# LayerNorm scale of the conformer convolution: the inverse square root moved from the scalar engine to a power on the Pool engine, with one activation table kept for the Silu section

A Trainium2 kernel in raw Bass, reviewed for correctness before it was run.

## The reference

~~~python
import jax, jax.numpy as jnp
from jax import lax
import numpy as np
D_MODEL = 1024
BATCH = 1
SEQ = 512
DEPTH = 2
DEC_BATCH = 8
DEC_SEQ = 8
PAST_LEN = 512
PAGE_SIZE = 128
N_HEADS = 16
HEAD_DIM = D_MODEL // N_HEADS
N_A_LAYERS = DEPTH // 2
N_B_LAYERS = DEPTH - N_A_LAYERS
CONV_A_WIDTH = 31
FFN_CONV_WIDTH = 3
D_FF = ((8 * D_MODEL // 3 + 255) // 256) * 256
Q_BLOCK = 128
EPS = 1e-6
SB_BIAS_INIT = -7.0
kernel_name = 'yoco_conformer_stickbreak_decoder_step'
def rmsnorm(x, g):
    xf = x.astype(jnp.float32)
    y = xf * lax.rsqrt(jnp.mean(xf * xf, axis=-1, keepdims=True) + EPS)
    return (y * g.astype(jnp.float32)).astype(x.dtype)
def layernorm(x, g, b):
    xf = x.astype(jnp.float32)
    mu = jnp.mean(xf, axis=-1, keepdims=True)
    var = jnp.mean(jnp.square(xf - mu), axis=-1, keepdims=True)
    y = (xf - mu) * lax.rsqrt(var + EPS)
    return (y * g.astype(jnp.float32) + b.astype(jnp.float32)).astype(x.dtype)
def modulated_rmsnorm(x, g, shift, scale):
    return rmsnorm(x, g) * (1 + scale[:, None, :]) + shift[:, None, :]
def causal_depthwise_conv(x, buf, w, b):
    width, ch = w.shape
    xp = jnp.concatenate([buf.astype(x.dtype), x], axis=1)
    y = lax.conv_general_dilated(xp, w[:, None, :].astype(x.dtype), window_strides=(1,), padding='VALID',
                                 dimension_numbers=('NWC', 'WIO', 'NWC'), feature_group_count=ch)
    return y + b, xp[:, -(width - 1):, :]
def conformer_conv(h, buf, w_in, w_dw, b_dw, ln_g, ln_b, w_out):
    a, gate = jnp.split(h @ w_in, 2, axis=-1)
    u = a * jax.nn.sigmoid(gate)
    u, tail = causal_depthwise_conv(u, buf, w_dw, b_dw)
    u = layernorm(u, ln_g, ln_b)
    return jax.nn.silu(u) @ w_out, tail
def conv_ffn(h, buf, w_up, w_dw, b_dw, w_down):
    g, val = jnp.split(h @ w_up, 2, axis=-1)
    g, tail = causal_depthwise_conv(g, buf, w_dw, b_dw)
    return (jax.nn.gelu(g) * val) @ w_down, tail
def _sb_block(q, k, v, bias, q_pos, k_pos):
    z = jnp.einsum('bqhd,bkhd->bhqk', q, k).astype(jnp.float32) * (HEAD_DIM ** -0.5)
    z = z + bias.astype(jnp.float32)[None, :, None, None]
    causal = k_pos[None, :] < q_pos[:, None]
    log_1m = jnp.where(causal, jax.nn.log_sigmoid(-z), 0.0)
    suffix = lax.cumsum(log_1m, axis=3, reverse=True) - log_1m
    att = jnp.where(causal, jnp.exp(jax.nn.log_sigmoid(z) + suffix), 0.0)
    return jnp.einsum('bhqk,bkhd->bqhd', att.astype(v.dtype), v)
def stick_breaking_attention(q, k, v, bias, q_offset):
    t_q = q.shape[1]
    outs = []
    for start in range(0, t_q, Q_BLOCK):
        end = min(start + Q_BLOCK, t_q)
        k_end = q_offset + end
        q_pos = q_offset + jnp.arange(start, end)
        k_pos = jnp.arange(k_end)
        outs.append(_sb_block(q[:, start:end], k[:, :k_end], v[:, :k_end], bias, q_pos, k_pos))
    return jnp.concatenate(outs, axis=1)
def trunk(x, c, conv_a_buf, ffn_buf, past_k, past_v, q_offset,
          w_ada, b_ada, g_pre_mix, g_post_mix, g_pre_ffn, g_post_ffn,
          w_a_in, w_a_dw, b_a_dw, ln_a_g, ln_a_b, w_a_out,
          g_kv, w_kv, w_q, w_o, b_sb, w_ffn_up, w_ffn_dw, b_ffn_dw, w_ffn_down):
    bsz, t_new, _ = x.shape
    mod = jnp.einsum('bd,lde->lbe', jax.nn.silu(c), w_ada) + b_ada[:, None, :]
    conv_tails, ffn_tails = [], []
    k_all = v_all = k_new = v_new = None
    for l in range(DEPTH):
        shift_m, scale_m, gate_m, shift_f, scale_f, gate_f = jnp.split(mod[l], 6, axis=-1)
        h = modulated_rmsnorm(x, g_pre_mix[l], shift_m, scale_m)
        if l < N_A_LAYERS:
            y, tail = conformer_conv(h, conv_a_buf[l], w_a_in[l], w_a_dw[l], b_a_dw[l],
                                     ln_a_g[l], ln_a_b[l], w_a_out[l])
            conv_tails.append(tail)
        else:
            j = l - N_A_LAYERS
            q = (h @ w_q[j]).reshape(bsz, t_new, N_HEADS, HEAD_DIM)
            o = stick_breaking_attention(q, k_all, v_all, b_sb[j], q_offset)
            y = o.reshape(bsz, t_new, N_HEADS * HEAD_DIM) @ w_o[j]
        x = x + gate_m[:, None, :] * rmsnorm(y, g_post_mix[l])
        h = modulated_rmsnorm(x, g_pre_ffn[l], shift_f, scale_f)
        y, tail = conv_ffn(h, ffn_buf[l], w_ffn_up[l], w_ffn_dw[l], b_ffn_dw[l], w_ffn_down[l])
        ffn_tails.append(tail)
        x = x + gate_f[:, None, :] * rmsnorm(y, g_post_ffn[l])
        if l == N_A_LAYERS - 1:
            k_flat, v_flat = jnp.split(rmsnorm(x, g_kv) @ w_kv, 2, axis=-1)
            k_new = k_flat.reshape(bsz, t_new, N_HEADS, HEAD_DIM)
            v_new = v_flat.reshape(bsz, t_new, N_HEADS, HEAD_DIM)
            if past_k is None:
                k_all, v_all = k_new, v_new
            else:
                k_all = jnp.concatenate([past_k.astype(k_new.dtype), k_new], axis=1)
                v_all = jnp.concatenate([past_v.astype(v_new.dtype), v_new], axis=1)
    return x, jnp.stack(conv_tails), jnp.stack(ffn_tails), k_new, v_new
def setup_inputs(seed: int = 0) -> dict:
    key = jax.random.key(seed)
    ks = iter(jax.random.split(key, 40))
    def nrm(shape, scale):
        return jax.random.normal(next(ks), shape, jnp.float32) * scale
    def gain(shape):
        return 1.0 + nrm(shape, 0.05)
    n_pages = PAST_LEN // PAGE_SIZE
    n_used = DEC_BATCH * n_pages
    n_phys = n_used + n_used // 4
    page_table = jax.random.permutation(next(ks), n_phys)[:n_used].reshape(DEC_BATCH, n_pages).astype(jnp.int32)
    hd = N_HEADS * HEAD_DIM
    return {
        'x_prompt': nrm((BATCH, SEQ, D_MODEL), 1.0),
        'x_sample': nrm((DEC_BATCH, DEC_SEQ, D_MODEL), 1.0),
        'c_prompt': nrm((BATCH, D_MODEL), 1.0),
        'c_sample': nrm((DEC_BATCH, D_MODEL), 1.0),
        'state_conv_a': nrm((N_A_LAYERS, DEC_BATCH, CONV_A_WIDTH - 1, D_MODEL), 0.5),
        'state_ffn_conv': nrm((DEPTH, DEC_BATCH, FFN_CONV_WIDTH - 1, D_FF), 1.0),
        'cache_k': nrm((n_phys, PAGE_SIZE, N_HEADS, HEAD_DIM), 1.0),
        'cache_v': nrm((n_phys, PAGE_SIZE, N_HEADS, HEAD_DIM), 1.0),
        'page_table': page_table,
        'w_ada': nrm((DEPTH, D_MODEL, 6 * D_MODEL), D_MODEL ** -0.5),
        'b_ada': nrm((DEPTH, 6 * D_MODEL), 0.02),
        'g_pre_mix': gain((DEPTH, D_MODEL)),
        'g_post_mix': gain((DEPTH, D_MODEL)),
        'g_pre_ffn': gain((DEPTH, D_MODEL)),
        'g_post_ffn': gain((DEPTH, D_MODEL)),
        'w_a_in': nrm((N_A_LAYERS, D_MODEL, 2 * D_MODEL), D_MODEL ** -0.5),
        'w_a_dw': nrm((N_A_LAYERS, CONV_A_WIDTH, D_MODEL), CONV_A_WIDTH ** -0.5),
        'b_a_dw': nrm((N_A_LAYERS, D_MODEL), 0.02),
        'ln_a_g': gain((N_A_LAYERS, D_MODEL)),
        'ln_a_b': nrm((N_A_LAYERS, D_MODEL), 0.02),
        'w_a_out': nrm((N_A_LAYERS, D_MODEL, D_MODEL), D_MODEL ** -0.5),
        'g_kv': gain((D_MODEL,)),
        'w_kv': nrm((D_MODEL, 2 * hd), D_MODEL ** -0.5),
        'w_q': nrm((N_B_LAYERS, D_MODEL, hd), 0.5 * D_MODEL ** -0.5),
        'w_o': nrm((N_B_LAYERS, hd, D_MODEL), hd ** -0.5),
        'b_sb': SB_BIAS_INIT + nrm((N_B_LAYERS, N_HEADS), 0.1),
        'w_ffn_up': nrm((DEPTH, D_MODEL, 2 * D_FF), D_MODEL ** -0.5),
        'w_ffn_dw': nrm((DEPTH, FFN_CONV_WIDTH, D_FF), FFN_CONV_WIDTH ** -0.5),
        'b_ffn_dw': nrm((DEPTH, D_FF), 0.02),
        'w_ffn_down': nrm((DEPTH, D_FF, D_MODEL), D_FF ** -0.5),
    }
def reference(x_prompt, x_sample, c_prompt, c_sample, state_conv_a, state_ffn_conv, cache_k, cache_v, page_table,
              w_ada, b_ada, g_pre_mix, g_post_mix, g_pre_ffn, g_post_ffn,
              w_a_in, w_a_dw, b_a_dw, ln_a_g, ln_a_b, w_a_out,
              g_kv, w_kv, w_q, w_o, b_sb, w_ffn_up, w_ffn_dw, b_ffn_dw, w_ffn_down):
    n_prompt = x_prompt.shape[0]
    conv_a_zero = jnp.zeros((N_A_LAYERS, n_prompt, CONV_A_WIDTH - 1, D_MODEL), x_prompt.dtype)
    ffn_zero = jnp.zeros((DEPTH, n_prompt, FFN_CONV_WIDTH - 1, D_FF), x_prompt.dtype)
    y_prompt, conv_a_prompt, ffn_conv_prompt, k_prompt, v_prompt = trunk(
        x_prompt, c_prompt, conv_a_zero, ffn_zero, None, None, 0,
        w_ada, b_ada, g_pre_mix, g_post_mix, g_pre_ffn, g_post_ffn,
        w_a_in, w_a_dw, b_a_dw, ln_a_g, ln_a_b, w_a_out,
        g_kv, w_kv, w_q, w_o, b_sb, w_ffn_up, w_ffn_dw, b_ffn_dw, w_ffn_down)
    n_seq, n_pages = page_table.shape
    past_len = n_pages * PAGE_SIZE
    past_k = cache_k[page_table].reshape(n_seq, past_len, N_HEADS, HEAD_DIM)
    past_v = cache_v[page_table].reshape(n_seq, past_len, N_HEADS, HEAD_DIM)
    y_sample, conv_a_sample, ffn_conv_sample, k_sample, v_sample = trunk(
        x_sample, c_sample, state_conv_a, state_ffn_conv, past_k, past_v, past_len,
        w_ada, b_ada, g_pre_mix, g_post_mix, g_pre_ffn, g_post_ffn,
        w_a_in, w_a_dw, b_a_dw, ln_a_g, ln_a_b, w_a_out,
        g_kv, w_kv, w_q, w_o, b_sb, w_ffn_up, w_ffn_dw, b_ffn_dw, w_ffn_down)
    return (y_prompt, y_sample, conv_a_prompt, conv_a_sample, ffn_conv_prompt, ffn_conv_sample,
            k_prompt, v_prompt, k_sample, v_sample)
_drawn_inputs = setup_inputs
def setup_inputs(seed=0):
    import zlib
    import numpy as np
    out = dict(_drawn_inputs(seed))
    spreads = {}
    factors = {'ln_a_b': 3.499, 'b_ffn_dw': 5.696}
    for name, (base, spread) in spreads.items():
        noise = np.random.default_rng([zlib.crc32(name.encode()), seed]).standard_normal(out[name].shape)
        drawn = base * np.exp(spread * noise) if base else spread * noise
        out[name] = __import__('jax').numpy.asarray(drawn.astype(out[name].dtype))
    for name, factor in factors.items():
        out[name] = (out[name] * factor).astype(out[name].dtype)
    return out
~~~

## The kernel before

This version passed the check below.

Parts that the change does not touch are left out, as marked.

~~~python
from collections import namedtuple
from contextlib import ExitStack
import numpy as np
import concourse.bass as bass
from concourse import mybir
F32 = mybir.dt.float32
F32R = mybir.dt.float32r
BF16 = mybir.dt.bfloat16
I32 = mybir.dt.int32
ALU = mybir.AluOpType
ACT = mybir.ActivationFunctionType
P = 128
D = 1024
C = D // P
TP = 512
NS, TS = 8, 8
TT = TP + NS * TS
HALF = TT // 2
HP = TP - HALF
NB = 1 + NS
DEPTH = 2
FF = 2816
FC = FF // P
FH = FC // 2
HEADS, HD = 16, 64
PAIRS = HEADS // 2
WA = 31
WF = 3
PAGE = 128
PAGES = 4
N_PHYS = 40
MODS = 6 * C
EPS = 1e-6
KEY_COLS = TP + (TP - 128) + 128 + (TP - 256)
EXP_CAP = float(np.exp(40.0))
LN_EXP = "natural_log_exp_and_others"
SIGMOID = "sigmoid_and_others"
PAR = {}
_at = 0
for _name, _n in (("g_pre_mix", 2 * C), ("g_post_mix", 2 * C), ("g_pre_ffn", 2 * C), ("g_post_ffn", 2 * C),
                  ("b_a_dw", C), ("ln_a_g", C), ("ln_a_b", C), ("g_kv", C), ("w_a_dw", C * WA),
                  ("b_ffn_dw", 2 * FC), ("w_ffn_dw", 2 * FC * WF), ("b_ada", 2 * MODS)):
    PAR[_name] = _at
    _at += _n
N_PAR = _at
ADA_TILES = 4
GROUP = ADA_TILES * 4
GROUPS = DEPTH * MODS // GROUP
PIECES = 2 * C
ADA_RING = 4
QUARTERS = 4
FIRST_CHUNKS = [q + C // 2 * j for q in range(QUARTERS) for j in range(2)]
HN = 3
CONSTS = 21
FIRST_CONSTS = 13
X_LOADS = 4
RING = 3
PE_TAPS = [0] * (C - 1) + [15]
POOL_TAPS = [9] * (C - 1) + [6]
DVE_TAPS = [WA - n - m for n, m in zip(PE_TAPS, POOL_TAPS)]
PRODS = 4
POOL_DONE = [sum(n - 1 for n in POOL_TAPS[:i]) for i in range(C + 1)]
PROD_READ = [POOL_DONE[i] + max(n, 1) for i in range(C) for n in range(POOL_TAPS[i])]
DIAG_TILE = 10
EARLY_TAPS = [20, 18, 16, 13, 12, 10, 3, 0]
SEQ_STEPS = 11
TURNS_FROM = [1] * (C - 1) + [3]
DVE_STEPS = [n + 1 for n in DVE_TAPS[:-1]] + [DVE_TAPS[-1] + 2]
TAP_DONE = [sum(DVE_STEPS[:i + 1]) for i in range(C)]
LATE_SUM = 2
MEANS_AHEAD = 5
PE_SUMS = [sum(n > 0 for n in PE_TAPS[:i + 1]) for i in range(C)]
DIAGS = [sum(PE_TAPS[:i + 1]) for i in range(C)]
BEFORE_BLOCK = [0] * 2 + [4] * 12 + [0] * 2
GROUP_END = {5: 1, 9: 2, 13: 3}
LATE_PIECES = PIECES * 4
OWN_TILE = range(LATE_PIECES + ADA_RING, LATE_PIECES + ADA_RING + 7)
AGAIN_AT = ((4608, 3), (9216, 4), (13312, 5), (23040, 7), (27648, 7), (32768, 7))
OWN_AGAIN = range(OWN_TILE.stop + ADA_RING, OWN_TILE.stop + ADA_RING + 6)
RING_PIECES = [n for n in range(PIECES, PIECES * GROUPS) if n not in OWN_TILE and n not in OWN_AGAIN]
RING_AT = {n: r for r, n in enumerate(RING_PIECES)}
# ... lines 82 to 108 left out
BLOCKS = _blocks_in_order()
FIRST, FINAL = {}, {}
# ... lines 111 to 115 left out
V_EARLY = 4
# ... lines 117 to 139 left out
LOAD, LOAD_FIRST, SLOT, PRIOR = _loads()
LOADS = len(LOAD_FIRST)
NEXT_LOADS = {p: [n for n in range(LOADS) if PRIOR[n] == p] for p in PRIOR if p >= 0}
O_LOAD = LOAD[O0]
KEY_SLOT_LOAD, LATE_LOAD = O_LOAD + 1, O_LOAD + 2
RING_SLOT = list(SLOT)
# ... lines 146 to 177 left out
BANK, FREE, DRAINED = _banks()
NORM_STEPS = [(0, n, None) for n in FIRST_CHUNKS]
# ... lines 180 to 184 left out
STEP = {key: o for o, key in enumerate(NORM_STEPS)}
NORM_OF = {"a_in": 0, "a_out": 1, "k": 3, "q": 4}
SHIFT = {0: (0, 0), 2: (0, 3 * C), 4: (1, 0), 5: (1, 3 * C)}
X_STAT_CHUNKS = 5
Chain = namedtuple("Chain", "r half norm ended y_stat scale square add x_stat norm_from tight")
def _chain(r, half, norm, phase, layer, tight):
    ended = FINAL[phase, layer, half]
# ... lines 192 to 198 left out
NORM_EVERY = 2
CHAINS = [_chain(0, 0, 2, "a_out", 0, True), _chain(0, 1, 2, "a_out", 0, False)._replace(y_stat=0),
# ... lines 201 to 203 left out
N_CHAINS = len(CHAINS)
SUM_PAIRS = 2
SUM_BANKS = (6, 7, 4, BANK[-3])
STATS = [(c, what) for c, ch in enumerate(CHAINS) for what in (("y", "x") if ch.norm is not None else ("y",))]
STAT_AT = {key: n for n, key in enumerate(STATS)}
SILU_AT = {2: (0,), 3: (1,), 4: (2, 3), 5: (4, 5), 6: (6, 7, 8)}
RS_OF = {(ch.norm, ch.half): STAT_AT[c, "x"] + 1 for c, ch in enumerate(CHAINS) if ch.norm is not None}
RS_OF.update({(4, h): RS_OF[3, h] for h in range(2)})
EDGES = [layer * (2 + 2 * FC) + 2 + (2 * i + 2 if h else 0) for layer in range(DEPTH) for h in range(2) for i in range(FC)]
LAST_DOWN = {(0, 1): FINAL["down", 0, 0], (1, 0): FINAL["down", 0, 1], (1, 1): FINAL["down", 1, 0]}
# ... lines 214 to 225 left out
def query_steps(b):
# ... lines 227 to 234 left out
    return made, split
def half_cols(h):
    return h * HALF, (h + 1) * HALF
def prompt_cols(h):
    return h * HALF, min((h + 1) * HALF, TP)
def trunk_kernel(nc, x_in, c_in, par_in, b_sb_in, w_ada, w_k8, w_down, state_a, state_f,
                 cache_kt, cache_v, page_table, y_out, conv_a_p, conv_a_s, ffn_tails, k_out, v_out):
    with ExitStack() as ctx:
# ... lines 243 to 257 left out
        def sem(name):
            return ctx.enter_context(nc.semaphore(name))
# ... lines 260 to 262 left out
        w_off = cursor[0]
        w_hi = [place(f"w_hi{s}", [P, FH * P], F32R) for s in range(RING)]
        w_lo = [place(f"w_lo{s}", [P, FH * P], F32R) for s in range(RING)]
        h_off = cursor[0]
        h_hi = place("h_hi", [P, C, TT], F32R)
        h_lo = place("h_lo", [P, C, TT], F32R)
        par = place("par", [P, N_PAR])
        bsb = place("bsb", [P, HEADS])
        bsb_sel = place("bsb_sel", [P, HEADS])
        bsb_row = place("bsb_row", [P, 1])
        one_row = place("one_row", [1, 64])
        mod = place("mod", [P, DEPTH, MODS, NB])
        a_mod = [place(f"a_mod{j}", [P, C, NB]) for j in range(2)]
        g_mod = [place(f"g_mod{j}", [P, C, NB]) for j in range(2)]
        mean_w = place("mean_w", [P, P])
        tri_r = place("tri_r", [P, P], F32R)
        neg_ones_r = place("neg_ones_r", [P, P], F32R)
        ident = place("ident", [P, P], BF16)
        mask = place("mask", [P, P], BF16)
        mask_new = place("mask_new", [P, NS * TS], BF16)
        eps_col = place("eps_col", [P, 1])
        rs = place("rs", [P, TT])
        pages = place("pages", [1, NS * PAGES], I32)
        four_diag = place("four_diag", [P, ADA_TILES, NB])
        y_off = cursor[0]
        y = place("y", [P, C, TT])
        tri_at = [y_off, y_off + C * TT * 4]
        tri_f = place("tri_f", [P, P], at=tri_at)
        neg_ones_f = place("neg_ones_f", [P, P], at=tri_at)
        q_t = place("q_t", [P, PAIRS, TT], at=[y_off, y_off + C * TT * 4])
        wide = region(2 * FC * HALF * 4)
        at = wide()
        for n in range(RING, C + 1):
            w_hi.append(place(f"w_hi{n}", [P, C * P], F32R, at=at))
            w_lo.append(place(f"w_lo{n}", [P, C * P], F32R, at=at))
        act_hi = place("act_hi", [P, FC, HALF], F32R, at := wide())
        act_lo = place("act_lo", [P, FC, HALF], F32R, at)
        u_p = place("u_p", [P, C, WA - 1 + TP], at=(at := wide()))
        diag = place("diag", [P, DIAG_TILE, P], at=at)
        tap_sum = place("tap_sum", [P, TP], at=at)
        first_at = wide()
        ada_u = [place(f"ada_u{j}", [P, C * P], at=first_at) for j in range(6)]
        assert at[0] <= first_at[0]
# ... lines 306 to 384 left out
        ps = ctx.enter_context(nc.psum_tensor("ps", [P, 8, 512], F32))
# ... lines 386 to 389 left out
        STAT, MEAN_BANK, TAP_BANK = 2, (0, 3), 1
# ... lines 391 to 396 left out
        def by_seq(ap):
            return ap.unsqueeze(3).to_broadcast([P, C, NS, TS])
        s_x = [sem(f"x_in{j}") for j in range(X_LOADS)]
        s_c, s_par, s_bsb, s_pages, s_state = (
            sem(n) for n in ("c_in", "par_in", "bsb_in", "pages_in", "conv_state_in"))
        s_fstate = sem("ffn_state_in")
        ident_ready, out_summed, out_copied = sem("sum_identity_made"), sem("output_summed"), sem("output_copied")
        s_const = sem("constants")
        w_in = [sem(f"w_in{s}") for s in range(RING)]
        s_hi, s_lo, gemm_done = sem("w_hi_made"), sem("w_lo_made"), sem("block_multiplied")
        pair_free = [sem(f"bank_pair_free{s}") for s in range(2)]
        bank_free = [sem(f"bank_free{s}") for s in range(8)]
        ada_in = [sem(f"ada_in{s}") for s in range(ADA_RING)]
        ada_first_in = [sem(f"ada_first_in{n}") for n in range(PIECES)]
        first_sq, first_acc, seq_made = (sem(n) for n in ("first_x_squared", "first_x_sq_added", "seq_products_made"))
        first_seq, first_seq_made, first_seq_hi, first_seq_low = (
            sem(f"first_seq_{n}") for n in ("step", "made", "rounded", "low_made"))
        first_copied, first_turned, first_ready, first_coef = (
            sem(f"first_{n}") for n in ("rows_copied", "rows_transposed", "mod_ready", "coefficients"))
        c_ready, ada_done, mod_ready, coef_ready = (
            sem(n) for n in ("c_silu", "ada_piece_done", "mod_ready", "coefficients"))
        mod_copied, mod_turned = sem("mod_rows_copied"), sem("mod_transposed")
        diag_made, taps_pe = sem("tap_diagonals_made"), sem("pe_taps_added")
        prod_made, pool_tap, conv_summed = sem("tap_product_made"), sem("pool_tap_added"), sem("conv_sums_added")
        sq_ready, sq_used, a_stat, a_rs = (sem(n) for n in ("sq_ready", "sq_summed", "ln_sum_done", "ln_scales"))
        a_ln = sem("ln_logarithm")
        ysq_ready, y_acc = sem("y_squared"), sem("y_sq_added")
        stat_done, ln_done, rs_ready = sem("stat_done"), sem("stat_logarithm"), sem("rs_ready")
        y_seq_scaled, y_normed, x_ready = sem("y_seq_scaled"), sem("y_normed"), sem("x_ready")
        xsq_ready, x_acc = sem("x_squared"), sem("x_sq_added")
        hn_made, hn_seq, silu_made, h_hi_ready, h_ready = (
            sem(n) for n in ("hn_made", "hn_seq_step", "silu_made", "h_hi_ready", "h_ready"))
        taps, conv_seq, conv_centred, pads_ready = (
            sem(n) for n in ("taps_added", "seq_taps_added", "conv_centred", "pads_zeroed"))
        cv_tap, conv_done, gelu_done = sem("cv_tap"), sem("conv_done"), sem("gelu_done")
        edge_put, tail_saved = sem("gate_edge_put"), sem("tail_saved")
        prod_done, act_hi_done, act_ready = sem("prod_done"), sem("act_hi_done"), sem("act_ready")
        v_act, v_dve = sem("v_read_act"), sem("v_read_dve")
        conv_stored, tails_stored, kv_stored, x_stored = (
            sem(n) for n in ("conv_stored", "tails_stored", "kv_stored", "x_stored"))
        bias_row, eyes_made = sem("bias_row_summed"), sem("two_identities_made")
        dec_joined = sem("decode_parts_joined")
        v_summed, v_new = sem("v_new_halves_summed"), sem("v_new_copied")
        buffers_free, new_step = sem("attention_buffers_free"), sem("new_step")
        k_in, v_in = ([sem(f"{n}_page_in{s}") for s in range(PAGES)] for n in "kv")
        k_used, q_staged, new_staged = (sem(n) for n in ("k_pages_used", "q_seq_staged", "att_new_staged"))
        z_done, exped, capped, lned, sp_done, suffixed, att_done, av_done = (
# ... lines 444 to 472 left out
        def _(sp):
# ... lines 474 to 531 left out
            for c in (N_CHAINS - 2, N_CHAINS - 1):
                lo, hi = half_cols(CHAINS[c].half)
                for p in range(C // 2):
                    if c < N_CHAINS - 1:
# ... lines 536 to 543 left out
        def _(pe):
# ... lines 545 to 563 left out
            def one_half(b, ready=None, kbs=None):
                bl, s = BLOCKS[b], SLOT[LOAD[b]]
                lo, hi = half_cols(bl.half)
                down = bl.phase == "down"
                whole = ready is None and kbs is None
# ... lines 569 to 599 left out
            def stat_matmuls(src, start, stop):
                for b in range(2):
                    mm = pe.matmul(ps[:, 2 * STAT + b, 0:HALF], lhsT=mean_w[:], rhs=src[:, b * HALF:(b + 1) * HALF],
                                   start=start, stop=stop)
                return mm
            def x_stat(c):
                bank = ps[:, 2 * STAT + CHAINS[c].half, 0:HALF]
                pe.wait_ge(x_acc, (C // 2) * (c + 1))
                pe.matmul(bank, lhsT=mean_w[:], rhs=x_sum[:, 0, :], start=True, stop=True).then_inc(stat_done, 1)
            def y_stat(c):
                bank = ps[:, 2 * STAT + CHAINS[c].half, 0:HALF]
                sums = y_sum[CHAINS[c].half]
                if c < N_CHAINS - 1:
# ... lines 613 to 690 left out
            first_pieces(0)
            pe.wait_ge(a_ln, 1)
            first_turn(0)
            first_pieces(1)
# ... lines 695 to 1030 left out
            for b in range(O0 + 1, len(BLOCKS)):
# ... lines 1032 to 1035 left out
                elif b != UP1 + 1:
                    next_block(b)
            lo, hi = half_cols(1)
            pe.wait_ge(ident_ready, 1)
            pe.wait_ge(bank_free[BANK[-3]], DRAINED[-3])
# ... lines 1041 to 1048 left out
        def _(act):
# ... lines 1050 to 1071 left out
            def h_step(norm, n, h):
                o = STEP[norm, n, h]
                act.wait_ge(hn_made, o + 1)
                if norm == 0:
                    act.activation(h_hi[:, n, 0:TP], h_first[:, n // (C // 2), :], ACT.Identity, bias=mod[:, 0, n, 0:1])\
                        .then_inc(h_hi_ready, 1)
                    return
                if norm == 4:
                    act.wait_ge(gemm_done, Q0 if h else K1)
                if n is None:
                    act.activation(h_hi[:, :, TP:TT], hn_s[:], ACT.Copy).then_inc(h_hi_ready, 1)
                    return
                lo, hi = half_cols(h) if norm == 3 else prompt_cols(h)
                if norm == 3:
                    act.activation(h_hi[:, n, lo:hi], hn[o % HN][:, 0:hi - lo], ACT.Copy).then_inc(h_hi_ready, 1)
                else:
                    layer, at = SHIFT[norm]
                    act.activation(h_hi[:, n, lo:hi], hn[o % HN][:, 0:hi - lo], ACT.Identity,
                                   bias=mod[:, layer, at + n, 0:1]).then_inc(h_hi_ready, 1)
            def silu_step(n, h):
                o = STEP[1, n, h]
                act.wait_ge(hn_made, o + 1)
                act.activation(hn[o % HN][:], hn[o % HN][:], ACT.Silu, bias=prm("ln_a_b", n), scale=prm("ln_a_g", n))\
                    .then_inc(silu_made, 1)
            def silu_hi(n, h):
                o = STEP[1, n, h]
                act.wait_ge(silu_made, h * C + n + 1)
                lo, hi = half_cols(h)
                act.activation(h_hi[:, n, lo:hi], hn[o % HN][:], ACT.Copy).then_inc(h_hi_ready, 1)
            def first_seq_round(q):
# ... lines 1102 to 1113 left out
            def first_copy(q):
                act.wait_ge(ada_done, 4 * (q + 1))
                act.activation(mod_t[:, q * P:(q + 1) * P], ps[:, 6 + q % 2, 0:P], ACT.Copy)\
                    .then_inc(quarter(first_copied, mod_copied, q)[0], 1)
            act.preload_act_table_set(LN_EXP)
            act.wait_ge(a_stat, 1)
            act.activation(two(rs[:]), slot(STAT), ACT.Ln, bias=eps_col[:, 0:1]).then_inc(a_ln, 1)
            act.wait_ge(a_ln, 1)
            act.activation(rs[:], rs[:], ACT.Exp, scale=-0.5).then_inc(a_rs, 1)
            first_copy(0)
            act.wait_ge(s_par, 16)
# ... lines 1125 to 1133 left out
            split(2)
            act.preload_act_table_set(SIGMOID)
            def seq_products(i, taps_of):
                if taps_of.start == 0:
# ... lines 1138 to 1140 left out
                for k in taps_of:
                    out, src, w = s_prod[:, :, :, k], u_s[:, i, :, k:k + TS], prm("w_a_dw", i * WA + k)
                    if k == 0:
                        ins = act.activation(out, src, ACT.Identity, bias=prm("b_a_dw", i), scale=w)
                    else:
                        ins = act.activation(out, src, ACT.Copy, scale=w)
                if taps_of.stop == WA:
                    ins.then_inc(seq_made, 1)
            def tap_products(i, part):
                if part.start == 0:
                    act.wait_ge(pair_free[1], i + 1)
                for n in part:
                    k, g = PE_TAPS[i] + n, sum(POOL_TAPS[:i]) + n
                    if g >= PRODS:
                        act.wait_ge(pool_tap, PROD_READ[g - PRODS])
                    act.activation(tap_prod[g % PRODS][:], u_p[:, i, k:k + TP], ACT.Copy, scale=prm("w_a_dw", i * WA + k))\
                        .then_inc(prod_made, 1)
            act.wait_ge(s_state, 16)
            for i in range(C):
# ... lines 1160 to 1166 left out
                if i in range(1, 6):
                    for k in range(2 * i - 2, 2 * i):
                        act.activation(diag[:, k, :], ident[:], ACT.Copy, scale=prm("w_a_dw", (C - 1) * WA + k))\
                            .then_inc(diag_made, 1)
                if i:
# ... lines 1172 to 1175 left out
                if i == C - 1:
                    act.wait_ge(gemm_done, 2 * C)
                    for k in range(DIAG_TILE, PE_TAPS[i]):
                        act.activation(diag_more[:, k - DIAG_TILE, :], ident[:], ACT.Copy, scale=prm("w_a_dw", i * WA + k))\
                            .then_inc(diag_made, 1)
                if i:
                    seq_products(i - 1, range(10, 20))
                    tap_products(i - 1, range(6, 8))
                    seq_products(i - 1, range(20, WA))
                    tap_products(i - 1, range(8, POOL_TAPS[i - 1]))
            tap_products(C - 1, range(0, 4))
            for n in range(4, POOL_TAPS[C - 1]):
                seq_products(C - 1, range(4 * (n - 4), 4 * (n - 3)))
                tap_products(C - 1, range(n, n + 1))
            seq_products(C - 1, range(4 * (POOL_TAPS[C - 1] - 4), WA))
            def ln_square(h, p):
                q = h * (C // 2) + p
                lo, hi = half_cols(h)
                act.wait_ge(conv_centred, q + 1)
                if q >= 2:
                    act.wait_ge(sq_used, q - 1)
                act.activation(two(sq_ln[p % 2][:]), y[:, 2 * p:2 * p + 2, lo:hi], ACT.Square).then_inc(sq_ready, 1)
            def ln_scale(h):
                lo, hi = half_cols(h)
                if h:
                    act.preload_act_table_set(LN_EXP)
                act.wait_ge(sq_used, (h + 1) * (C // 2))
                act.activation(rs[:, lo:hi], ps[:, 2 * STAT + h, 0:HALF], ACT.Ln, bias=eps_col[:, 0:1]).then_inc(a_ln, 1)
                act.wait_ge(a_ln, 2 + h)
                act.activation(rs[:, lo:hi], rs[:, lo:hi], ACT.Exp, scale=-0.5).then_inc(a_rs, 1)
            def ln_silu(n, h):
                if n < C:
                    silu_step(n, h)
                if n:
                    silu_hi(n - 1, h)
            act.preload_act_table_set(LN_EXP)
            for p in range(C // 2):
                ln_square(0, p)
            ln_scale(0)
            for n in range(C + 1):
                if n == 3:
                    act.wait_ge(ada_done, OWN_AGAIN.stop)
                ln_silu(n, 0)
                if n % 2:
                    ln_square(1, n // 2)
            copy_group(GROUPS - 2)
            ln_scale(1)
            def stat_scale(c, what):
                e, h = STAT_AT[c, what], CHAINS[c].half
                lo, hi = half_cols(h)
                if c < N_CHAINS - 1:
                    act.preload_act_table_set(LN_EXP)
                act.wait_ge(stat_done, e + 1)
                act.activation(rs[:, lo:hi], ps[:, 2 * STAT + h, 0:HALF], ACT.Ln, bias=eps_col[:, 0:1]).then_inc(ln_done, 1)
                act.wait_ge(ln_done, e + 1)
                act.activation(rs[:, lo:hi], rs[:, lo:hi], ACT.Exp, scale=-0.5).then_inc(rs_ready, 1)
            def square_pair(c, p):
                lo, hi = half_cols(CHAINS[c].half)
                act.wait_ge(x_ready, c * (C // 2) + p + 1)
                spare = CHAINS[c].tight and p == 2
# ... lines 1236 to 1255 left out
            def drain_y(b):
# ... lines 1257 to 1260 left out
                if b == len(BLOCKS) - 1:
                    act.preload_act_table_set(LN_EXP)
                act.wait_ge(gemm_done, b + 1)
                if pos == 0:
# ... lines 1265 to 1267 left out
                act.activation(y_sq[pos % 2][:] if pos else y_sum[bl.half][:], bank, ACT.Square).then_inc(ysq_ready, 1)
                ins = act.activation(y[:, n, lo:hi], bank[:, 0:hi - lo], ACT.Copy, scale=g_mod[r % 2][:, n, 0:1])
                if bl.half:
                    ins = act.activation(y[:, n, TP:TT], bank[:, HP:HALF], ACT.Copy)
                ins.then_inc(bank_free[BANK[b]], 1)
            def drain_gate(b):
# ... lines 1274 to 1284 left out
                if g > 0:
                    act.wait_ge(gelu_done, g)
                act.activation(cv[:], bank, ACT.Identity, bias=prm("b_ffn_dw", f), scale=prm("w_ffn_dw", f * WF + 2))\
                    .then_inc(bank_free[BANK[b]], 1)
            def drain_value(b):
# ... lines 1290 to 1306 left out
            def after_block(b):
# ... lines 1308 to 1314 left out
                elif bl.phase == "k":
                    lo, hi = half_cols(bl.half)
                    act.wait_ge(gemm_done, b + 1)
                    act.activation(k_t[:, bl.unit, lo:hi], ps[:, BANK[b], 0:HALF], ACT.Copy).then_inc(bank_free[BANK[b]], 1)
# ... lines 1319 to 1328 left out
                elif bl.phase == "q":
                    lo, hi = half_cols(bl.half)
                    act.wait_ge(gemm_done, b + 1)
                    act.activation(q_t[:, bl.unit, lo:hi], ps[:, BANK[b], 0:HALF], ACT.Copy, scale=HD ** -0.5)\
                        .then_inc(bank_free[BANK[b]], 1)
                for norm, n, h in query_steps(b)[1]:
# ... lines 1335 to 1345 left out
            def first_exp(j, i):
                act.wait_ge(z_done, 2 * i + (j + 1))
                act.activation(att[j][:], z_cols(j), ACT.Exp, bias=bsb[:, 2 * i + j:2 * i + j + 1]).then_inc(exped, 1)
            def ln(j, i):
                act.wait_ge(capped, 2 * i + (j + 1))
                act.activation(att[j][:], att[j][:], ACT.Ln, bias=1.0).then_inc(lned, 1)
            def softplus_hi(j, i):
                act.wait_ge(sp_done, 2 * i + (j + 1))
# ... lines 1354 to 1356 left out
            def weights(j, i):
                act.wait_ge(suffixed, 2 * i + (j + 1))
                act.activation(w_att[j][:], z_cols(j), ACT.Exp, bias=bsb[:, 2 * i + j:2 * i + j + 1]).then_inc(att_done, 1)
            def seq_weights(i):
                act.wait_ge(seq_suffixed, i + 1)
                act.activation(att_s[:], ps[:, 7, :], ACT.Exp).then_inc(seq_att, 1)
            def seq_copy(i):
                act.wait_ge(k_used, i + 1)
                act.activation(z_seq[:], ps[:, 7, :], ACT.Identity, bias=bsb_row[:]).then_inc(seq_z_copied, 1)
            def seq_exp(i):
                act.wait_ge(seq_turned, i + 1)
                act.activation(att_s[:], ps[:, 7, :], ACT.Exp).then_inc(seq_exped, 1)
            def seq_ln(i):
                act.wait_ge(seq_capped, i + 1)
                act.activation(att_s[:], att_s[:], ACT.Ln, bias=1.0).then_inc(seq_lned, 1)
            act.wait_ge(s_const, CONSTS)
            act.preload_act_table_set(LN_EXP)
            for n in range(C):
                after_block(Q1 + n)
# ... lines 1376 to 1388 left out
            act.wait_ge(new_step, 2)
            act.activation(new_sp, ps[:, 7, :], ACT.Exp).then_inc(new_step, 1)
            act.wait_ge(new_step, 4)
            act.activation(new_sp, new_sp, ACT.Ln, bias=1.0).then_inc(new_step, 1)
            first_exp(0, 1)
            act.wait_ge(new_step, 7)
            act.activation(att_new[:].rearrange("p a q -> p (a q)"), ps[:, 7, :], ACT.Exp).then_inc(new_step, 1)
            first_exp(1, 1)
            act.wait_ge(bias_row, 1)
# ... lines 1398 to 1428 left out
            for b in range(O0, len(BLOCKS)):
                after_block(b)
            lo, hi = half_cols(1)
            for p in range(SUM_PAIRS):
                act.wait_ge(out_summed, p + 1)
# ... lines 1434 to 1437 left out
        def _(dve):
# ... lines 1439 to 1463 left out
            COEF = {0: (0, 1), 2: (1, 3), 4: (0, 5), 5: (1, 7)}
            def norm_make(norm, n, h):
# ... lines 1466 to 1484 left out
                if norm == 1:
                    dve.wait_ge(a_rs, 2 + h)
                    dve.tensor_tensor(out, y[:, n, lo:hi], rs[:, lo:hi], ALU.mult).then_inc(hn_made, 1)
                else:
                    scalar = prm("g_kv", n) if norm == 3 else a[:, n, 0:1]
# ... lines 1490 to 1526 left out
            def first_make(n):
# ... lines 1528 to 1531 left out
                dve.scalar_tensor_tensor(out=h_first[:, n // (C // 2), :], in0=x[:, n, 0:TP], scalar=a_mod[0][:, n, 0:1],
                                         in1=rs[:, 0:TP], op0=ALU.mult, op1=ALU.mult).then_inc(hn_made, 1)
            def first_low(n):
                dve.wait_ge(h_hi_ready, STEP[0, n, None] + 1)
# ... lines 1536 to 1538 left out
            for q in range(QUARTERS):
                first_mod(q)
                if q == 0:
                    dve.wait_ge(a_rs, 1)
                first_make(q)
                first_make(q + C // 2)
# ... lines 1545 to 1672 left out
            def scale_pair(c, p):
                ch = CHAINS[c]
                lo, hi = half_cols(ch.half)
                t = y[:, 2 * p:2 * p + 2, lo:hi]
                if p == 0 and ch.half:
# ... lines 1678 to 1680 left out
                dve.wait_ge(rs_ready, STAT_AT[c, "y"] + 1)
                dve.tensor_tensor(t, t, rs[:, lo:hi].unsqueeze(1).to_broadcast([P, 2, HALF]), ALU.mult).then_inc(y_normed, 1)
                if c == N_CHAINS - 1 and p < SUM_PAIRS:
                    return
# ... lines 1685 to 1698 left out
            def chain_steps(b):
                for c, ch in enumerate(CHAINS):
# ... lines 1701 to 1703 left out
                    for p in range(C // 2):
                        if at == min(ch.scale[p], end):
                            scale_pair(c, p)
                    if ch.norm is None:
# ... lines 1708 to 1877 left out
                cap(1, i)
                softplus(0, i)
                softplus(1, i)
                seq_o_copy(i - 1)
                softplus_lo(0, i)
                softplus_lo(1, i)
                seq_o(i - 1)
                pair_o(i - 1)
                seq_cap(i)
                seq_max(i)
            dve.wait_ge(k_used, NS)
            split(KEY_SLOT_LOAD)
            pair_o(PAIRS - 1)
            seq_o_copy(PAIRS - 1)
            seq_o(PAIRS - 1)
            split(LATE_LOAD)
            for b in range(O0, len(BLOCKS)):
                after_block(b)
        @block.gpsimd
        def _(pool):
            pool.memset(c_act[:], 0.0).then_inc(pads_ready, 1)
            pool.memset(eps_col[:], EPS).then_inc(s_const, 1)
            pool.memset(mean_w[:], 1.0 / D).then_inc(s_const, 1)
            pool.memset(one_row[:], 1.0).then_inc(s_const, 1)
            pool.memset(neg_ones_f[:], -1.0).then_inc(s_const, 1)
            pool.memset(ident[:], 1.0).then_inc(s_const, 1)
            pool.memset(mask[:], -1e30).then_inc(s_const, 1)
            pool.memset(mask_new[:], 0.0).then_inc(s_const, 1)
            pool.memset(tri_f[:], -1.0).then_inc(s_const, 1)
            pool.memset(four_diag[:], 1.0).then_inc(s_const, 1)
            pool.wait_ge(s_const, 9)
            pool.affine_select(out=tri_f[:], in_=tri_f[:], compare_op=ALU.is_ge, fill=0.0, base=0, pattern=[[-1, P]],
                               channel_multiplier=1).then_inc(s_const, 1)
            pool.affine_select(out=ident[:], in_=ident[:], compare_op=ALU.is_equal, fill=0.0, base=0,
                               pattern=[[-1, P]], channel_multiplier=1).then_inc(s_const, 1)
            pool.affine_select(out=mask[:], in_=mask[:], compare_op=ALU.is_ge, fill=0.0, base=0, pattern=[[-1, P]],
                               channel_multiplier=1).then_inc(s_const, 1)
            pool.affine_select(out=four_diag[:], in_=four_diag[:], compare_op=ALU.is_equal, fill=0.0, base=0,
                               pattern=[[-32, ADA_TILES], [-1, NB]], channel_multiplier=1).then_inc(s_const, 1)
            pool.wait_ge(s_const, 10)
            pool.tensor_copy(tri_r[:], tri_f[:]).then_inc(s_const, 1)
            pool.tensor_copy(neg_ones_r[:], neg_ones_f[:]).then_inc(s_const, 1)
            m3 = mask_new[:].rearrange("p (s q) -> p s q", s=NS)
            for n, (base, cm, pattern) in enumerate(((-1, -1, [[TS, NS], [1, TS]]), (0, 1, [[-TS, NS], [0, TS]]),
                                                     (TS - 1, -1, [[TS, NS], [0, TS]]))):
                pool.wait_ge(s_const, 15 + n)
                pool.affine_select(out=m3, in_=m3, compare_op=ALU.is_ge, fill=-1e30, base=base, pattern=pattern,
                                   channel_multiplier=cm).then_inc(s_const, 1)
            pool.wait_ge(a_rs, 1)
            for j in range(X_LOADS):
                pool.wait_ge(s_x[j], 16)
            pool.tensor_tensor(hn_s[:], x[:, :, TP:TT], rs[:, TP:TT].unsqueeze(1).to_broadcast([P, C, TT - TP]),
                               ALU.mult).then_inc(first_seq, 1)
            for q in range(QUARTERS):
                t = pair_of(hn_s, q).rearrange("p c (s t) -> p c s t", s=NS)
                scale, shift = (pair_of(m, q)[:, :, 1:NB].unsqueeze(3).to_broadcast([P, 2, NS, TS])
                                for m in (a_mod[0], mod[:, 0, 0:C]))
                pool.wait_ge(*quarter(first_coef, coef_ready, q))
                pool.wait_ge(first_seq, 1 + q)
                pool.tensor_tensor(t, t, scale, ALU.mult).then_inc(first_seq, 1)
                pool.wait_ge(first_seq, 2 + q)
                pool.tensor_tensor(t, t, shift, ALU.add).then_inc(first_seq_made, 1)
# ... lines 1940 to 1999 left out
                def save_tail(i):
                    b, j = FIRST["up", layer, 1] + 2 * i, (g0 + i) % 2
                    pool.wait_ge(edge_put, EDGES[g0 + i])
                    wait_drained(pool, b)
                    pool.tensor_copy(tails[:, i, 0:2], g_pad[j][:, HP:HP + 2])
                    pool.tensor_copy(tails[:, i, 2:].rearrange("p (s t) -> p s t", t=2), g_seq[j][:, :, TS:TS + 2])\
                        .then_inc(tail_saved, 1)
                pool.wait_ge(tail_saved, g0)
                pool.wait_ge(s_fstate, 16 * (layer + 1))
                put_edge(0)
                for i in range(FC):
                    if i + 1 < FC:
                        put_edge(i + 1)
                    save_tail(i)
                if layer == DEPTH - 1:
                    pool.wait_ge(gemm_done, FINAL["up", layer, 1] + 1)
                    pool.tensor_copy(ident_sum[:], ident[:]).then_inc(ident_ready, 1)
                pool.wait_ge(tail_saved, g0 + FC)
                pool.dma_start(ffn_tails[layer], tails[:]).then_inc(tails_stored, 16)
            pool.wait_ge(mod_ready, GROUPS)
            pool.dma_start(f_state[:], state_f[0]).then_inc(s_fstate, 16)
            first_half(0)
            second_half(0)
            pool.wait_ge(gemm_done, FINAL["down", 0, 1] + 1)
            for j in range(2):
                r = slice(64 * j, 64 * j + 64)
                for a in range(2):
                    pool.tensor_copy(two_eyes[r, 64 * a:64 * a + 64], ident[r, r]).then_inc(eyes_made, 1)
            pool.wait_ge(eyes_made, 4)
            for g in range(C // 2):
                pair = slice(2 * g, 2 * g + 2)
                pool.wait_ge(h_ready, STEP[3, 2 * g + 1, 1] + 1)
                for j, part in enumerate((h_hi, h_lo)):
                    pool.tensor_copy(h_dec[:, pair, 64 * j:64 * j + 64], part[:, pair, TP:TT]).then_inc(dec_joined, 1)
            pool.wait_ge(v_act, 5)
            pool.wait_ge(v_dve, 4)
            pool.wait_ge(v_new, 2)
            pool.dma_start(v_out[0:TP].rearrange("(t p) c -> p t c", p=P), v_n[:, 0:4, :]).then_inc(kv_stored, 16)
            pool.dma_start(v_out[TP:TT], v_n[0:TT - TP, 4, :]).then_inc(kv_stored, 16)
            for b in (Q0 - 2, Q0 - 1):
                wait_drained(pool, b)
            pool.dma_start(k_out, k_t[:]).then_inc(kv_stored, 16)
            pool.wait_ge(tails_stored, 16)
# ... lines 2043 to 2089 left out
_OUTS = [("y_t", (P, C, TT)), ("conv_a_p", (P, C, WA - 1)), ("conv_a_s", (P, C, NS, WA - 1 + TS)),
# ... lines 2091 to 2096 left out
def kernel(**inputs):
# ... lines 2098 to 2142 left out
    args = {name: nc.dram_tensor(f"{name}_dram", a.shape, mybir.dt.from_np(a.dtype), kind="ExternalInput").ap()
            for name, a in arrays.items()}
    outs = {name: nc.dram_tensor(f"{name}_dram", shape, F32, kind="ExternalOutput").ap() for name, shape in
# ... lines 2146 to 2159 left out
~~~

## The change

The LayerNorm after the depthwise convolution took its inverse standard deviation as Ln followed by Exp on the scalar engine, so the Ln/Exp table had to alternate with the Silu table. The scalar engine now only moves variance plus epsilon out of PSUM with an Identity activation. The Pool engine raises that to the power -0.5, using a constant column `half_col`. The scalar engine can then hold the Silu table through squares, copies and Silu for both halves, which saves table loads and two activations.

~~~diff
--- before.py
+++ after.py
@@ -34,8 +34,9 @@
 KEY_COLS = TP + (TP - 128) + 128 + (TP - 256)
 EXP_CAP = float(np.exp(40.0))
 LN_EXP = "natural_log_exp_and_others"
 SIGMOID = "sigmoid_and_others"
+SILU = "silu_and_others"
 PAR = {}
 _at = 0
 for _name, _n in (("g_pre_mix", 2 * C), ("g_post_mix", 2 * C), ("g_pre_ffn", 2 * C), ("g_post_ffn", 2 * C),
                   ("b_a_dw", C), ("ln_a_g", C), ("ln_a_b", C), ("g_kv", C), ("w_a_dw", C * WA),
@@ -280,8 +281,9 @@
         ident = place("ident", [P, P], BF16)
         mask = place("mask", [P, P], BF16)
         mask_new = place("mask_new", [P, NS * TS], BF16)
         eps_col = place("eps_col", [P, 1])
+        half_col = place("half_col", [P, 1])
         rs = place("rs", [P, TT])
         pages = place("pages", [1, NS * PAGES], I32)
         four_diag = place("four_diag", [P, ADA_TILES, NB])
         y_off = cursor[0]
@@ -418,9 +420,9 @@
         mod_copied, mod_turned = sem("mod_rows_copied"), sem("mod_transposed")
         diag_made, taps_pe = sem("tap_diagonals_made"), sem("pe_taps_added")
         prod_made, pool_tap, conv_summed = sem("tap_product_made"), sem("pool_tap_added"), sem("conv_sums_added")
         sq_ready, sq_used, a_stat, a_rs = (sem(n) for n in ("sq_ready", "sq_summed", "ln_sum_done", "ln_scales"))
-        a_ln = sem("ln_logarithm")
+        a_ln, half_made = sem("ln_logarithm"), sem("exponent_made")
         ysq_ready, y_acc = sem("y_squared"), sem("y_sq_added")
         stat_done, ln_done, rs_ready = sem("stat_done"), sem("stat_logarithm"), sem("rs_ready")
         y_seq_scaled, y_normed, x_ready = sem("y_seq_scaled"), sem("y_normed"), sem("x_ready")
         xsq_ready, x_acc = sem("x_squared"), sem("x_sq_added")
@@ -1196,20 +1198,16 @@
                     act.wait_ge(sq_used, q - 1)
                 act.activation(two(sq_ln[p % 2][:]), y[:, 2 * p:2 * p + 2, lo:hi], ACT.Square).then_inc(sq_ready, 1)
             def ln_scale(h):
                 lo, hi = half_cols(h)
-                if h:
-                    act.preload_act_table_set(LN_EXP)
                 act.wait_ge(sq_used, (h + 1) * (C // 2))
-                act.activation(rs[:, lo:hi], ps[:, 2 * STAT + h, 0:HALF], ACT.Ln, bias=eps_col[:, 0:1]).then_inc(a_ln, 1)
-                act.wait_ge(a_ln, 2 + h)
-                act.activation(rs[:, lo:hi], rs[:, lo:hi], ACT.Exp, scale=-0.5).then_inc(a_rs, 1)
+                act.activation(rs[:, lo:hi], ps[:, 2 * STAT + h, 0:HALF], ACT.Identity, bias=eps_col[:, 0:1]).then_inc(a_ln, 1)
             def ln_silu(n, h):
                 if n < C:
                     silu_step(n, h)
                 if n:
                     silu_hi(n - 1, h)
-            act.preload_act_table_set(LN_EXP)
+            act.preload_act_table_set(SILU)
             for p in range(C // 2):
                 ln_square(0, p)
             ln_scale(0)
             for n in range(C + 1):
@@ -1895,8 +1893,9 @@
                 after_block(b)
         @block.gpsimd
         def _(pool):
             pool.memset(c_act[:], 0.0).then_inc(pads_ready, 1)
+            pool.memset(half_col[:], -0.5).then_inc(half_made, 1)
             pool.memset(eps_col[:], EPS).then_inc(s_const, 1)
             pool.memset(mean_w[:], 1.0 / D).then_inc(s_const, 1)
             pool.memset(one_row[:], 1.0).then_inc(s_const, 1)
             pool.memset(neg_ones_f[:], -1.0).then_inc(s_const, 1)
@@ -2017,8 +2016,13 @@
                 pool.wait_ge(tail_saved, g0 + FC)
                 pool.dma_start(ffn_tails[layer], tails[:]).then_inc(tails_stored, 16)
             pool.wait_ge(mod_ready, GROUPS)
             pool.dma_start(f_state[:], state_f[0]).then_inc(s_fstate, 16)
+            pool.wait_ge(half_made, 1)
+            for h in range(2):
+                lo, hi = half_cols(h)
+                pool.wait_ge(a_ln, 2 + h)
+                pool.tensor_tensor(rs[:, lo:hi], rs[:, lo:hi], half_col[:].to_broadcast([P, HALF]), ALU.pow).then_inc(a_rs, 1)
             first_half(0)
             second_half(0)
             pool.wait_ge(gemm_done, FINAL["down", 0, 1] + 1)
             for j in range(2):
~~~

## The check

The check is the build for the chip, then a run in the instruction-level simulator with its race detector on. The run must end, and the outputs must be finite and agree with the reference within bounds. The ways it can end:

A. it passes
B. a data race: two accesses to the same memory (SBUF, PSUM or DRAM) that nothing orders, a PSUM bank conflict among them
C. a semaphore race: a wait that different increments can meet, or an increment or clear that is not ordered with a wait and can change what the wait sees
D. deadlock or hang: instructions wait on each other for ever, whether the build finds the cycle, the simulator stops, or the run times out
E. NaN or inf turns up in an output or on the way
F. wrong values: finite, but they differ from the reference by more than the check allows
G. a read of memory that was never written or still holds another tile's data, or an access out of bounds
H. the build refuses the kernel: no space, an operand or instruction that the hardware rules do not allow, or a check of the builder such as low-precision accumulation
I. the chip stops the program with an error

## The review, before the run

**Where the new Pool work sits in its stream.** This place deserves the least trust. The two `ALU.pow` instructions follow `pool.wait_ge(mod_ready, GROUPS)` and the `f_state` load. Nothing in `a_rs` beyond 1 can happen until that wait passes.

`GROUPS = DEPTH * MODS // GROUP` is 2·48/16 = 6, so the wait needs all six modulation groups. Group 0 is the quartered first group. `BEFORE_BLOCK` issues 4 pieces before each of 12 blocks, and `GROUP_END = {5: 1, 9: 2, 13: 3}` closes groups 1 to 3. `LATE_PIECES = PIECES * 4` = 64 leaves groups 4 and 5 (pieces 64 to 95) for later.

A group's rows are copied out of PSUM, then transposed, then made ready (`mod_copied`, `mod_turned`, `mod_ready`). The scalar engine issues `copy_group(GROUPS - 2)` only after the loop `for n in range(C + 1)` of `ln_silu(n, 0)`. Whether the argument 4 names the fifth group or the last one, `mod_ready` cannot reach 6 before this copy.

The chain from there is:
- ACT: `silu_step(0, 0)` does `act.wait_ge(hn_made, o + 1)` with `o = STEP[1, 0, 0]`.
- DVE: `norm_make(1, 0, 0)` does `dve.wait_ge(a_rs, 2 + h)`, which is 2.
- Pool: the increment of `a_rs` to 2 is the first pow, behind `mod_ready >= 6`.
- `mod_ready` 6 needs the late group's copy, which stands behind the Silu loop on ACT.

This is a cycle ACT → DVE → Pool → ACT. Before the change ACT raised `a_rs` itself in `ln_scale(0)`, so Pool could wait on `mod_ready` without holding anyone up. The bodies of `copy_group` and of the group's DVE step are not shown. A way out would need `mod_ready` to reach 6 without a group copied at that point, and nothing visible offers one.

For the second half, `ln_scale(1)` comes after that copy, and its pow sits in the same Pool section.

**Semaphore counts.** `a_ln` goes 1 (first norm), 2, 3, and Pool waits for `2 + h`. `a_rs` goes 1 from ACT, then 2 and 3 from Pool, matching the DVE waits. The counts match; only the order is at fault. `half_made` has one increment and one wait.

**Races on `rs`.** ACT writes `rs[:, lo:hi]`; Pool reads and writes it after `a_ln`; DVE reads it after `a_rs`. Halves are 0:288 and 288:576, so they are disjoint. The earlier users of `rs` are ordered against the Identity write exactly as against the old Ln write. `half_col` is written by Pool and read by Pool after `half_made`.

**PSUM.** The same bank is read by the same engine after the same `sq_used` wait. Pool touches only SBUF, so its ban from PSUM is respected.

**Constants and space.** The memset of `half_col` does not count into `s_const`, so the waits for 9, 10 and 15+n still hold. It adds one fp32 column; whether that fits cannot be seen in full, but one column is little.

**Build rules.** Operand shapes are [P, 288] for both inputs, with `half_col[:].to_broadcast([P, HALF])`. A `pow` in a Pool `tensor_tensor` and the set name `silu_and_others` are not confirmed by the code shown, so a small risk of refusal remains.

**Numerics.** (mean square + 1e-6)^-0.5 is the same quantity as exp(-0.5·ln(·)), and its base is positive. Later Ln/Exp users reload their table in `stat_scale`, in the last `drain_y` or before the attention. No fault here.

Chances: A 6%, B 2%, C 1%, D 83%, E 1%, F 1%, G 1%, H 5%, I 0%.
Forecast: D

## The result

The version deadlocked.

~~~text
DeadlockException: Deadlock detected!
simulate(): machine quiescent with 9 timeline(s) still parked — deadlock:
  core 0 I-13829: parked on SemWait { wait: SyncWait { sync_type: semaphore, id: 188, ant_name: Some("hn_made"), wait_mode: sem_ge_imm, wait_value: Some(9), wait_reg: None }, receive_overhead_ns: 8 }
  core 0 I-13831: parked on DeviceAcquire { device: Engine { engine: Activation, component: WAIT_STAGE }, role: OTHER, parts: DeviceParts { mask: 65535, mode: 0 } }
  core 0 I-13833: parked on DeviceAcquire { device: Engine { engine: Activation, component: WAIT_STAGE }, role: OTHER, parts: DeviceParts { mask: 65535, mode: 0 } }
  core 0 I-13835: parked on DeviceAcquire { device: Engine { engine: Activation, component: WAIT_STAGE }, role: OTHER, parts: DeviceParts { mask: 65535, mode: 0 } }
  core 0 I-17374: parked on SemWait { wait: SyncWait { sync_type: semaphore, id: 175, ant_name: Some("ln_scales"), wait_mode: sem_ge_imm, wait_value: Some(2), wait_reg: None }, receive_overhead_ns: 7 }
  core 0 I-17376: parked on DeviceAcquire { device: Engine { engine: DVE, component: WAIT_STAGE }, role: OTHER, parts: DeviceParts { mask: 65535, mode: 0 } }
  core 0 I-20374: parked on SemWait { wait: SyncWait { sync_type: semaphore, id: 163, ant_name: Some("mod_ready"), wait_mode: sem_ge_imm, wait_value: Some(6), wait_reg: None }, receive_overhead_ns: 8 }
  core 0 I-2769: parked on SemWait { wait: SyncWait { sync_type: semaphore, id: 192, ant_name: Some("h_ready"), wait_mode: sem_ge_imm, wait_value: Some(9), wait_reg: None }, receive_overhead_ns: 12 }
  core 0 I-415: parked on SemWait { wait: SyncWait { sync_type: semaphore, id: 162, ant_name: Some("ada_piece_done"), wait_mode: sem_ge_imm, wait_value: Some(86), wait_reg: None }, receive_overhead_ns: 0 }
  Core 0: DVE waits for PL, PL waits for DVE.
  Core 0: DVE is stuck at I-17374 (TensorTensor, kernel.py:1485): ln_scales (Sem175) is 1 and must be >= 2. PL I-20377 (TensorTensor, kernel.py:2024) would add 1, but comes 2 instructions after I-20374, where PL is stuck; 1 more instruction would add to it.
  Core 0: PL is stuck at I-20374 (DMACopy, kernel.py:2019): mod_ready (Sem163) is 4 and must be >= 6. DVE I-17430 (TensorTensor, kernel.py:1461) would add 1, but comes 33 instructions after I-17374, where DVE is stuck; 1 more instruction would add to it.
  Core 0: SP is stuck at I-415 (DMACopy, kernel.py:494): ada_piece_done (Sem162) is 85 and must be >= 86. PE I-2798 (Matmult, kernel.py:649) would add 1, but comes 24 instructions after I-2769, where PE is stuck; 10 more instructions would add to it.
[cut]
~~~

## The repair

A later version passed the same check. Against the failing version:

~~~diff
--- before.py
+++ after.py
@@ -2009,25 +2009,25 @@
                 for i in range(FC):
                     if i + 1 < FC:
                         put_edge(i + 1)
                     save_tail(i)
                 if layer == DEPTH - 1:
                     pool.wait_ge(gemm_done, FINAL["up", layer, 1] + 1)
                     pool.tensor_copy(ident_sum[:], ident[:]).then_inc(ident_ready, 1)
                 pool.wait_ge(tail_saved, g0 + FC)
                 pool.dma_start(ffn_tails[layer], tails[:]).then_inc(tails_stored, 16)
-            pool.wait_ge(mod_ready, GROUPS)
-            pool.dma_start(f_state[:], state_f[0]).then_inc(s_fstate, 16)
             pool.wait_ge(half_made, 1)
             for h in range(2):
                 lo, hi = half_cols(h)
                 pool.wait_ge(a_ln, 2 + h)
                 pool.tensor_tensor(rs[:, lo:hi], rs[:, lo:hi], half_col[:].to_broadcast([P, HALF]), ALU.pow).then_inc(a_rs, 1)
+            pool.wait_ge(mod_ready, GROUPS)
+            pool.dma_start(f_state[:], state_f[0]).then_inc(s_fstate, 16)
             first_half(0)
             second_half(0)
             pool.wait_ge(gemm_done, FINAL["down", 0, 1] + 1)
             for j in range(2):
                 r = slice(64 * j, 64 * j + 64)
                 for a in range(2):
                     pool.tensor_copy(two_eyes[r, 64 * a:64 * a + 64], ident[r, r]).then_inc(eyes_made, 1)
             pool.wait_ge(eyes_made, 4)
             for g in range(C // 2):
~~~

## Which parts matter

Each of these was run through the same check:

- only the part of the repair at lines 2018 to 2019 (from `pool.wait_ge(mod_ready, GROUPS)`) of the failing version: deadlocked, as before
- only the part of the repair at lines 2025 to 2025 (from `first_half(0)`) of the failing version: deadlocked, as before

## Why

The fault is where the two new Pool powers stand in Pool's program. They come after a wait that can only be met by work that itself needs the first power.

**Pool order.** The lines run in this order:
1. `pool.wait_ge(mod_ready, GROUPS)`
2. `pool.dma_start(f_state[:], state_f[0]).then_inc(s_fstate, 16)`
3. the loop whose `ALU.pow` ends in `.then_inc(a_rs, 1)`

`GROUPS` is 2·48/16 = 6.

**DVE order.** In `norm_make` for norm 1, `dve.wait_ge(a_rs, 2 + h)` guards the multiply by `rs`. The tool places DVE at I-17374, kernel.py:1485, waiting for 2, so this is half 0. The next increment of `mod_ready` on DVE, I-17430 at kernel.py:1461, comes 33 instructions later, and the one remaining increment lies further on still.

**The cycle.** `mod_ready` stands at 4, as four finished groups would give. Pool needs 6 before it reaches the pow that raises `a_rs` from 1 to 2. DVE needs `a_rs` at 2 before it reaches either missing increment of `mod_ready`. The tool says it as "DVE waits for PL, PL waits for DVE."

Before the change ACT raised `a_rs` in `ln_scale`, so Pool could sit at the `mod_ready` wait without holding DVE.

**The other stuck engines.**
- ACT waits for `hn_made` at 9. The eight entries of `FIRST_CHUNKS` account for the first eight steps, so this fits the first `silu_step`. `copy_group(GROUPS - 2)` comes later in ACT's order.
- PE waits for `h_ready` at 9, ahead of 11 further increments of `ada_piece_done`. 85 + 11 = 96, which is 6 groups of `PIECES` = 16.
- SP waits for the 86th piece.

Eleven of the last group's sixteen pieces therefore also lie behind the normalised activations, so the cycle does not hang on DVE's order alone.

**The repair.** It moves the `mod_ready` wait and the `f_state` load below the pow loop. Pool then raises `a_rs` once `a_ln` has reached 2 and then 3. Both are ACT increments, and neither can depend on Pool work after this loop, since the repaired version ran through. DVE proceeds, and Pool waits for the last groups after both powers, when it no longer holds DVE at `a_rs`. This cures the fault: no wait is dropped, and the load still follows `mod_ready`. `half_col`, its memset, the Identity activation and the `SILU` preload are unchanged in the passing version and have no part in the fault.

**The part runs.** Both halves of the move are needed.
- Adding the wait and load above `first_half(0)` alone leaves the old wait ahead of the powers, so the same cycle stands.
- Deleting the old pair alone also deadlocked. That removes the load of `state_f[0]`, which raises `s_fstate`, while `pool.wait_ge(s_fstate, 16 * (layer + 1))` still asks for 16. A deadlock there fits, but no tool text for that run is printed, so its exact place is not settled.

Also not settled is whether moving only the pow loop to some other earlier point in Pool's stream would serve (not run).

## On a chip

The kernel would hang on a chip too. The engines run separate instruction streams that meet only at semaphores, and the Trainium skill's "Debugging Trainium Hangs" lists an unsatisfiable set of semaphore waits as a cause of a hang. The cycle lies in the kernel's own program order and owes nothing to simulator timing; no chip run is shown.

## The review in hindsight

The forecast and the cause were right. The deciding step was to set the new pow against Pool's program order and count `GROUPS` as 6: "the first pow, behind `mod_ready >= 6`". It then asked what a `mod_ready` of 6 needs. The tool's `mod_ready` of 4 agrees with the review's account of groups 1 to 3 closed early and groups 4 and 5 late, and its `ln_scales` of 1 with the first pow not yet run.

One detail differs. The review closed the cycle through ACT: "This is a cycle ACT → DVE → Pool → ACT." The tool reports a shorter one, because DVE's own increments of `mod_ready` come after its `a_rs` wait. ACT's copy behind the Silu loop is a further obstacle on the same path, consistent with ACT being parked at `hn_made` 9. The review did say that the group's DVE step was not available to it, so the longer route was a sound way to reach the answer.

It also left the `ALU.pow` on Pool and the table set name as a small risk of refusal. The repaired version passed with both unchanged, which closes that doubt for this check.

## What to carry to other kernels

When a computation moves from one engine to another, its semaphore increment moves into a new program order. List every wait that now stands ahead of it on the new engine, and for each ask whether the work that meets that wait needs the moved result. A wait that was harmless because the work that meets it needed nothing that engine does after the wait can close a cycle as soon as a producer is placed behind it. Matching counts of increments and waits do not show this; here they matched and the kernel still deadlocked.
